# A change to a kernel

A Trainium2 kernel in raw Bass. Each change is traced through the code before it is run; then its result is given, and at the end why.

## The inputs

From the reference program:

~~~python
D_MODEL = 1024
BATCH = 1
SEQ = 256
DEPTH = 2
CHUNK = 64
MIX_WIDTH = D_MODEL
RWKV_HEADS = 8
RWKV_HEAD_DIM = 64
RWKV_WIDTH = RWKV_HEADS * RWKV_HEAD_DIM
DECAY_LORA = 64
ICL_LORA = 64
GATE_LORA = 128
RWKV_IN = 3 * RWKV_WIDTH + DECAY_LORA + ICL_LORA + GATE_LORA
RET_HEADS = 4
RET_QK_DIM = 64
RET_V_DIM = 128
RET_QK_WIDTH = RET_HEADS * RET_QK_DIM
RET_V_WIDTH = RET_HEADS * RET_V_DIM
RET_IN = 2 * RET_QK_WIDTH + 2 * RET_V_WIDTH
PROJ_WIDTH = RWKV_IN + RET_IN
D_FF = 2816
ROPE_BASE = 10000.0
NORM_EPS = 1e-6
LN_X_EPS = 64e-5
HEAD_DIM = 64
A_Q_HEADS = 8
A_KV_HEADS = 2
A_GROUP = A_Q_HEADS // A_KV_HEADS
WINDOW = 128
BLOCK = 128
ROPE_THETA = 500000.0
ROPE_DIM = HEAD_DIM // 4
A_WIDTH = A_Q_HEADS * HEAD_DIM
KV_WIDTH = A_KV_HEADS * HEAD_DIM
B_GROUPS = 8
B_GROUP_DIM = 64
B_WIDTH = B_GROUPS * B_GROUP_DIM
CHUNK_2 = 128
EVEN_IN_WIDTH = A_WIDTH + 2 * KV_WIDTH + 2 * B_WIDTH
EVEN_MIX_WIDTH = A_WIDTH + B_WIDTH
POOL_WINDOWS = (2, 4, 8, 16)
MEM_LEN = 256
def setup_inputs(seed=0):
    out = dict(first_inputs(seed))
    for name, value in second_inputs(seed + 1).items():
        if name != "x":
            out[name + "_2"] = value
    return out
def setup_inputs(seed=0):
    import zlib
    import numpy as np
    out = dict(_drawn_inputs(seed))
    spreads = {}
    factors = {'ln_x_b': 2.745,
     'l0_sinks_2': 8.0,
     'l0_sgu_ln_g_2': 2.97,
     'l0_sgu_ln_b_2': 8.0,
     'l1_ln3_b_2': 2.861}
    for name, (base, spread) in spreads.items():
        noise = np.random.default_rng([zlib.crc32(name.encode()), seed]).standard_normal(out[name].shape)
        drawn = base * np.exp(spread * noise) if base else spread * noise
        out[name] = __import__('jax').numpy.asarray(drawn.astype(out[name].dtype))
    for name, factor in factors.items():
        out[name] = (out[name] * factor).astype(out[name].dtype)
    return out
~~~

## The kernel

This version passes the check below. Parts that the changes do not touch are left out, as marked.

~~~python
from contextlib import ExitStack
import numpy as np
import concourse.bass as bass
from concourse import mybir
F32 = mybir.dt.float32
F32R = mybir.dt.float32r
BF16 = mybir.dt.bfloat16
I32 = mybir.dt.int32
ALU = mybir.AluOpType
ACT = mybir.ActivationFunctionType
AX = mybir.AxisListType
ds = bass.ds
P = 128
D = 1024
S = 256
NT = S // P
KB = D // P
DEPTH = 2
FF = 2816
CHUNK = 64
RH, RN = 8, 64
RW = RH * RN
LORA = 256
RWKV_IN = 3 * RW + LORA
RET_IN = 1536
PROJ = RWKV_IN + RET_IN
QCOL = RWKV_IN
VCOL = QCOL + 512
GCOL = VCOL + 512
RETH = 4
DECAY = -float(np.exp(-0.5))
GW = 416
STEPS_FFN = FF // P
TURNS_FFN = STEPS_FFN // 2
T_IDENT, T_CUMI, T_CUMX, T_TOT, T_LMASK, T_LEV, T_ROT, T_DIST = 0, 128, 256, 384, 392, 904, 1672, 1800
T_RES = T_DIST
T_DW = 384
T2 = T_DIST + RETH * T_DW
T_SWA, T_TRI, T_INV, T_LT = 0, 384, 512, 520
T2_SMALL = 536
T_POOL = T2 + T2_SMALL
T3 = T_POOL + 4 * NT * S
R_IOTA, R_BEFORE, R_ONE, R_KEY, R_ID, R_RANK = 0, 128, 256, 384, 400, 416
T3_WIDTH = 672
T_ALL = T3 + T3_WIDTH
ALPHA = (2.0 * DEPTH) ** 0.25
W0 = 448
QH, HD = 8, 64
SW = 384
SG = 8
XH = 4
NE = 16
TOP = 2
ND = 3
NL, NP = 5, 4
CAPS = tuple(-(-(TOP * S // rank) // 4) * 4 for rank in range(ND + 1, ND + NL + 1))
SLOT_AT = tuple(sum(CAPS[:i]) for i in range(NL + 1))
LARGE = SLOT_AT[NL]
SLOTS = LARGE + P * NP
HALF = P // 2
assert TOP * S // (ND + NL + 1) <= HALF and NE == ND + NL + 2 * NP
NB = NL + NP
ROWS = CAPS + (P,) * NP
BLOCK_AT = SLOT_AT + tuple(LARGE + P * (p + 1) for p in range(NP))
UNITS = KB * 4
PARTS = 12
PC = PARTS * NP
NSLOT = 5
NQ = PARTS * ND
TURNED = NB + 2 * ND
TURN_P, TURN_D = (6, 9, 12, 13), ((7, 8), (10, 11), (14, 15))
SILUS = NB + ND
SILU_P, SILU_D = (7, 8, 10, 12), (6, 9, 11)
HID_P, HID_D = (6, 8, 10, 11), (7, 9, 12)
CPS = ((0, 0), (3, 0), (0, 0), (3, 0), (2, 0), (0, 0), (2, 0), (1, 1), (0, 0), (3, 0), (0, 0), (3, 0),
       (2, 0), (0, 0), (0, 0), (3, 0), (0, 0), (1, 0), (0, 0), (1, 2), (0, 0), (3, 0), (2, 0), (0, 0),
# ... lines 77 to 84 stand in the diff
NRAW = 6
UB, GB = 4, 5
POOLS = (2, 4, 8, 16)
def tables():
    t = np.zeros((P, T_ALL), np.float64)
    j = np.arange(P)[:, None]
    i = np.arange(P)[None, :]
    same = j // CHUNK == i // CHUNK
    t[:, T_IDENT:T_IDENT + P] = j == i
    t[:, T_CUMI:T_CUMI + P] = DECAY * (same & (j <= i))
    t[:, T_CUMX:T_CUMX + P] = DECAY * (same & (j < i))
    t[:, T_TOT:T_TOT + 2] = DECAY * (j // CHUNK == np.arange(2)[None, :])
    for n in range(4):
        t[:, T_LMASK + n * P:T_LMASK + (n + 1) * P] = same & ((j < i) if n % 2 == 0 else (j <= i))
    for n in range(6):
        s = 2 ** n
        t[:, T_LEV + n * P:T_LEV + (n + 1) * P] = (j // (2 * s) == i // (2 * s)) & (j % (2 * s) < s) & (i % (2 * s) >= s)
    half = 32
    inv = (1.0 / (np.float32(10000.0) ** np.linspace(0.0, 1.0, half, dtype=np.float32))).astype(np.float32)
    for n in range(NT):
        ang = ((np.arange(P) + n * P).astype(np.float32)[:, None] * inv[None, :]).astype(np.float32).astype(np.float64)
        t[:, T_ROT + n * 32:T_ROT + (n + 1) * 32] = np.cos(ang)
        t[:, T_ROT + 64 + n * 32:T_ROT + 64 + (n + 1) * 32] = np.sin(ang)
    for h in range(RETH):
        lg = np.log(1.0 - 2.0 ** (-5.0 - h))
        for c0, js, qs in ((0, np.arange(P), np.arange(S)), (S, np.arange(P) + P, np.arange(P) + P)):
            w = np.exp(lg * np.abs(qs[None, :] - js[:, None])) * (js[:, None] // CHUNK <= qs[None, :] // CHUNK) / 8.0
            t[:, T_DIST + h * T_DW + c0:T_DIST + h * T_DW + c0 + len(qs)] = w
    q = np.arange(P)[:, None]
    t[:, T2:T2 + P] = np.where(i <= q, 0.0, -1e30)
    t[:, T2 + P:T2 + 2 * P] = np.where(i > q, 0.0, -1e30)
    t[:, T2 + 2 * P:T2 + 3 * P] = np.where(i <= q, 0.0, -1e30)
    t[:, T2 + T_TRI:T2 + T_TRI + P] = j <= i
    t[:, T2 + T_INV:T2 + T_INV + 8] = (np.float32(500000.0) ** (-(np.arange(8, dtype=np.float32) * 2.0 / 16))).astype(np.float32)
    t[:, T2 + T_LT:T2 + T_LT + 16] = [b < a for a in range(4) for b in range(4)]
    to = np.arange(S)[None, :]
    for g, win in enumerate(POOLS):
        for n in range(NT):
            js = np.arange(P)[:, None] + n * P
            c0 = T_POOL + (g * NT + n) * S
            t[:, c0:c0 + S] = ((js <= to) & (js > to - win)) / np.minimum(to + 1, win) - (js == to)
    r = t[:, T3:]
    r[:, R_IOTA:R_IOTA + P] = i
    r[:, R_BEFORE:R_BEFORE + P] = j < i
    r[:, R_ONE:R_ONE + P] = 1
    r[:, R_KEY:R_KEY + NE] = NE - 1 - np.arange(NE)
    r[:, R_ID:R_ID + NE] = np.arange(NE)
    r[:, R_RANK:R_RANK + NE * NE] = np.arange(NE * NE) // NE
    return t.astype(np.float32)
VEC_LAYER = 63
RSQ = 7
SPLIT_AT = (0, 1, 2, 1)
CR = 2
ORDER = (3, 4, 1, 2, 0, 5, 6, 7)
MIX_SLOT = (2, 0, 1)
OUT_CHUNKS = ((0, 2), (0, 3), (1, 2), (1, 3), (0, 0), (0, 1), (1, 0), (1, 1))
OUT_BANK = (2, 6)
TURN_OUT = (2, 3, 0, 1)
NORMS = 3 * DEPTH + 1
MASKS = ((0, 0), (1, 0), (0, 1), (1, 1)) + tuple((lev, hf) for lev in range(2, 6) for hf in range(2))
SHIFTS = 5
LAST_TURN = 20
POOL_GROUPS_AT = 40
def both_blocks(nc, A, out):
    ctx = ExitStack()
    with ctx:
        def sb(name, shape, dt=F32):
            return ctx.enter_context(nc.sbuf_tensor(name, shape, dt))
        def sem(name):
            return ctx.enter_context(nc.semaphore(name))
        PS = ctx.enter_context(nc.psum_tensor("PS", [P, 8, 512], F32))
        tab = sb("tab", [P, T_RES])
        x = sb("x", [P, NT, D])
        xn_at = nc.sbuf_base
        xn = sb("xn", [P, NT, D])
        xT_at = nc.sbuf_base
        xTh = sb("xTh", [P, KB, S], F32R)
        xTl = sb("xTl", [P, KB, S], F32R)
        solve_a = nc.alloc_sbuf_tensor_at("solve_a", [P, KB * S], F32, offset=xT_at)
        solve_b = nc.alloc_sbuf_tensor_at("solve_b", [P, KB * S], F32, offset=xT_at + 4 * KB * S)
# ... lines 165 to 289 left out
        iota, before, ones = (rt_tab[:, c0:c0 + P] for c0 in (R_IOTA, R_BEFORE, R_ONE))
# ... lines 291 to 345 left out
        group_out = sem("group_out")
# ... lines 347 to 427 left out
        pickT_psum = sem("pickT_psum")
        pickT_ready = sem("pickT_ready")
# ... lines 430 to 494 left out
        def _(sp):
# ... lines 496 to 521 left out
            def steps_split(steps):
                for m in range(2):
                    hold(sp, lo_done[m], steps + CR)
# ... lines 525 to 712 left out
        def _(act):
# ... lines 714 to 760 left out
            def experts(l):
# ... lines 762 to 802 left out
                for u in range(0, UNITS, 2):
                    act.wait_ge(gat_psum, UNITS * l + u + 1)
                    dst = xgh[:, u // 2] if u < 2 * KB else xgp[0][:, u // 2 - KB]
                    nc.scalar.activation(dst, PS[:, UNIT_BANKS[u % 6], 0:dst.shape[1]], ACT.Copy).then_inc(gat_hi, 1)
# ... lines 807 to 850 left out
            with act.Fori(0, DEPTH) as l:
# ... lines 852 to 871 left out
                def evac_in(n):
# ... lines 873 to 878 left out
                    last.then_inc(group_out, 1)
                def shift_rows(n):
                    cols = shift_cols(n)
                    act.wait_ge(group_out, 10 * l + n + 1 + CR)
# ... lines 883 to 924 left out
                act.wait_ge(group_out, 10 * l + 8 + CR)
# ... lines 926 to 976 left out
            def evac(n, dst, rooted=False):
                act.wait_ge(chunk_used, group_used(n))
                b = 2 * (n % 2)
                if rooted:
                    for t in range(NT):
                        last = nc.scalar.activation(dst[:, t], PS[:, b + t, 0:dst.shape[2]], ACT.Copy, scale=root[:, t:t + 1])
                    last.then_inc(group_out, 1)
                    return
                nc.scalar.activation(dst, PS[:, b:b + 2, 0:dst.shape[2]] if len(dst.shape) == 3 else PS[:, b:b + 2, :], ACT.Copy)\
                    .then_inc(group_out, 1)
            def evac_turned(n, dst, j):
                act.wait_ge(chunk_used, group_used(n))
                b = 2 * (n % 2)
                nc.scalar.activation(dst[:, 4 * j:4 * j + 4, :].rearrange("p k s -> p (k s)"), PS[:, b:b + 2, :].rearrange("p b n -> p (b n)"),
                                     ACT.Copy).then_inc(group_out, 1)
# ... lines 992 to 1002 left out
            for l in range(DEPTH):
# ... lines 1004 to 1007 left out
                if l == 0:
# ... lines 1009 to 1021 left out
                    act.wait_ge(group_out, n + CR)
# ... lines 1023 to 1099 left out
                for b in range(NB):
                    act.wait_ge(pickT_psum, (NB + 1) // 2 * l + b // 2 + 1)
                    nc.scalar.activation(pickT[0:ROWS[b], b], PS[0:ROWS[b], TURN_BANKS[b // 2], b % 2 * S:(b % 2 + 1) * S], ACT.Copy).then_inc(pickT_ready, 1)
# ... lines 1103 to 1108 left out
        def _(dve):
# ... lines 1110 to 1113 left out
            dve.sem_inc(hT_ready, CR)
            for m in range(3):
                dve.sem_inc(lo_done[m], CR)
# ... lines 1117 to 1191 left out
            with dve.Fori(0, DEPTH) as l:
# ... lines 1193 to 1225 left out
                for n in range(1, 8):
# ... lines 1227 to 1244 left out
                    if n == 6:
# ... lines 1246 to 1252 left out
                        dve.wait_ge(group_out, 10 * l + 6 + CR)
# ... lines 1254 to 1410 left out
                for j in range(2):
# ... lines 1412 to 1418 left out
                    TTop(xs, xs, PS[:, OUT_BANK[j]:OUT_BANK[j] + 2, :], ALU.add).then_inc(group_out, 1)
                    dve.wait_ge(group_out, 10 * l + 8 + j + 1 + CR)
# ... lines 1421 to 1450 left out
            def residual(n, k):
# ... lines 1452 to 1458 left out
                nc.vector.scalar_tensor_tensor(out=xs, in0=xs, scalar=ALPHA, in1=PS[:, 0:2, :], op0=ALU.mult, op1=ALU.add).then_inc(group_out, 1)
                dve.wait_ge(group_out, n + 1 + CR)
# ... lines 1461 to 1473 left out
                dve.sem_inc(group_out, 1)
# ... lines 1475 to 1478 left out
            def window_attention():
# ... lines 1480 to 1510 left out
                dve.wait_ge(group_out, 24 + CR)
# ... lines 1512 to 1599 left out
            def experts(l):
# ... lines 1601 to 1717 left out
                for u in range(1, UNITS, 2):
                    dve.wait_ge(gat_psum, UNITS * l + u + 1)
                    dst = xgl[:, u // 2] if u < 2 * KB else xgp[1][:, u // 2 - KB]
                    nc.vector.tensor_copy(dst, PS[:, UNIT_BANKS[u % 6], 0:dst.shape[1]]).then_inc(gat_lo, 1)
# ... lines 1722 to 1766 left out
            for l in range(DEPTH):
# ... lines 1768 to 1774 left out
                else:
# ... lines 1776 to 1779 left out
                    for j in range(2):
                        turn_scaled(16, pscale, range(2 * j, 2 * j + 2), 0)
                        dve.wait_ge(xT_dve, 4 * 16 + 2 * j + 2)
                        dve.sem_inc(group_out, 1)
# ... lines 1784 to 1803 left out
        def _(pe):
# ... lines 1805 to 1809 left out
            pe.sem_inc(group_out, CR)
# ... lines 1811 to 1814 left out
            def warm(count, bank=5):
                for _ in range(count):
                    mm(PS[:, bank, :], zero[:, 0:P], zero[:], start=True, stop=True)
            def turn_x(r, halves=False):
                for part in range(2):
                    pe.wait_ge(xn_ready, 2 * r + part + 1)
                    for k in range(4 * part, 4 * part + 4) if halves else range(KB):
                        for t in range(NT) if halves else (part,):
                            last = nc.tensor.transpose(PS[:, 4 + k // 2, (2 * (k % 2) + t) * P:(2 * (k % 2) + t + 1) * P], x[:, t, k * P:(k + 1) * P], ident)
                        if k % 2 and (halves or part):
                            last.then_inc(xT_psum, 1)
                    if part == 0:
                        warm(2, 0)
            def turn_rows(r, src=xn, wait=True):
                pe.wait_ge(xn_ready, 2 * r + 2)
                for b in range(4):
                    for n in range(4):
                        last = nc.tensor.transpose(PS[:, 4 + b, n * P:(n + 1) * P], src[:, n % 2, (2 * b + n // 2) * P:(2 * b + n // 2 + 1) * P], ident)
                    last.then_inc(xT_psum, 1)
                if wait:
                    turned(r)
            def turned(r):
                pe.wait_ge(xT_act, 4 * r + 4)
                hold(pe, xT_dve, 4 * r + 4)
            def gate_up_half(turn, j, m, r=None):
                pe.wait_ge(lo_done[m], 2 * turn + j + 1 + CR)
                if m == 0:
                    pe.wait_ge(hT_ready, 2 * turn + j + 1)
                for k in range(KB):
                    if r is not None and m == 0 and k % 2 == 0:
                        pe.wait_ge(xT_dve, 4 * r + k // 2 + 1)
                    out_, ks = PS[:, 4 + j, m * S:(m + 1) * S], slice(k * P, (k + 1) * P)
                    mm(out_, whi[:, m, ks], xTh[:, k, :], start=(k == 0), stop=False)
                    mm(out_, whi[:, m, ks], xTl[:, k, :], start=False, stop=False)
                    last = mm(out_, wlo[:, m, ks], xTh[:, k, :], start=False, stop=(k == KB - 1))
                last.then_inc(used[m], 1)
            def gate_up(turn, j, r=None):
                for m in range(2):
                    gate_up_half(turn, j, m, r)
            def down(turn, j, opens=False, ends=False):
                slot = 1 if ends else 2
                pe.wait_ge(lo_done[2], 2 * turn + j + 1 + CR)
                pe.wait_ge(hT_ready, 2 * turn + j + 1 + CR)
                for t in range(NT):
                    ts = slice(t * P, (t + 1) * P)
                    for n in range(2):
                        out_, ns = PS[:, 2 * t + n, :], slice(n * 512, (n + 1) * 512)
                        mm(out_, hTh[:, j, ts], whi[:, slot, ns], start=opens, stop=False, skip_group_check=True)
                        mm(out_, hTh[:, j, ts], wlo[:, slot, ns], start=False, stop=False, skip_group_check=True)
                        last = mm(out_, hTl[:, j, ts], whi[:, slot, ns], start=False, stop=False, skip_group_check=True)
                    if ends and t == 0:
                        last.then_inc(tile_done, 1)
                last.then_inc(used[2], 1)
            def step(turn, j):
                gate_up(turn + j, 1 - j)
                down(turn, j)
            def ffn(t0, r, ask):
                for b in range(4):
                    mm(PS[:, b, :], zero[:, 0:P], zero[:], start=True, stop=False, skip_group_check=True)
                gate_up(t0, 0, r)
                pe.wait_ge(rs_given, ask + 1)
                for t in range(NT):
                    last = mm(PS[:, 6, t * P:(t + 1) * P], root[:, t:t + 1].to_broadcast([P, P]), ident, start=True, stop=True)
                last.then_inc(root_spread, 1)
                with pe.Fori(0, TURNS_FFN - 1) as g:
                    for j in range(2):
                        step(t0 + g, j)
                step(t0 + TURNS_FFN - 1, 0)
                down(t0 + TURNS_FFN - 1, 1, ends=True)
            def count(l):
                pe.wait_ge(routed, 8 * l + 2)
                for t in range(NT):
                    last = mm(PS[:, UB, 0:NE], ones, sel[:, t * NE:(t + 1) * NE], start=(t == 0), stop=(t == 1))
                last.then_inc(rt_psum, 1)
            def position(l):
                pe.wait_ge(routed, 8 * l + 3)
                mm(PS[:, UB, 32:32 + NE], before, selr[:, 0:NE], start=True, stop=True)
                mm(PS[:, UB, 32 + NE:32 + 2 * NE], ones, selr[:, 0:NE], start=True, stop=False)
                mm(PS[:, UB, 32 + NE:32 + 2 * NE], before, selr[:, NE:2 * NE], start=False, stop=True).then_inc(rt_psum, 1)
            def gather(l):
# ... lines 1895 to 1900 stand in the diff
                                                       pick[:, t, BLOCK_AT[b]:BLOCK_AT[b + 1]].bitcast(F32), ident)
                        if b % 2 or b == NB - 1:
                            last.then_inc(pickT_psum, 1)
                mm(PS[:, UB, 64:64 + NE], zero[:, 0:P], zero[:, 0:NE], start=True, stop=False, skip_group_check=True)
                for i in range(NL):
                    for t in range(NT):
                        c = t * NE + ND + i
                        mm(PS[0:CAPS[i], UB, 64 + ND + i:65 + ND + i], pick[:, t, SLOT_AT[i]:SLOT_AT[i + 1]].bitcast(F32), wr[:, c:c + 1],
                           start=False, stop=False, skip_group_check=True)
                for p in range(NP):
                    for t in range(NT):
                        for e in range(2):
                            c, c0 = t * NE + ND + NL + 2 * p + e, LARGE + P * p + HALF * e
                            last = mm(PS[HALF * e:HALF * e + HALF, UB, 64 + ND + NL + p:65 + ND + NL + p], pick[:, t, c0:c0 + HALF].bitcast(F32), wr[:, c:c + 1],
                                      start=False, stop=False, skip_group_check=True)
                last.then_inc(rt_psum, 1)
                pe.wait_ge(xr_split, 2 * l + 2)
                for u in range(UNITS):
                    k, bank = u // 2 % KB, UNIT_BANKS[u % 6]
                    ks = slice(k * P, (k + 1) * P)
                    if u < 6:
                        pe.wait_ge(pickT_ready, NB * l + min(2 * u + 2, NB))
                    elif u % 2 == 0:
                        pe.wait_ge(gat_hi, UNITS // 2 * l + (u - 6) // 2 + 1)
                    else:
                        pe.wait_ge(gat_lo, UNITS // 2 * l + (u - 6) // 2 + 1)
                    if u < 2 * KB:
                        for t in range(NT):
                            last = mm(PS[:, bank, 0:LARGE], (xrh, xrl)[u % 2][:, t, ks], pick[:, t, 0:LARGE], start=(t == 0), stop=(t == 1))
                    else:
                        c0 = LARGE + u % 2 * 2 * P
                        for t in range(NT):
                            mm(PS[:, bank, 0:2 * P], xrh[:, t, ks], pick[:, t, c0:c0 + 2 * P], start=(t == 0), stop=False)
                            last = mm(PS[:, bank, 0:2 * P], xrl[:, t, ks], pick[:, t, c0:c0 + 2 * P], start=False, stop=(t == 1))
                    last.then_inc(gat_psum, 1)
                pe.wait_ge(pickT_ready, NB * (l + 1))
                pe.wait_ge(routed, 8 * l + 8)
            def experts(l):
                n = 0
                def up_or_gate(i, bank):
                    nonlocal n
                    C, c0 = CAPS[i], SLOT_AT[i]
                    for c in range(4):
                        pe.wait_ge(e_lo, NC * l + n + 1)
                        hi, lo = e_w(n)
                        for k in range(2):
                            kk_, ws = 2 * c + k, slice(k * 512, (k + 1) * 512)
                            mm(PS[0:C, bank, :], xgh[:, kk_, c0:c0 + C], hi[:, ws], start=(kk_ == 0), stop=False)
                            mm(PS[0:C, bank, :], xgh[:, kk_, c0:c0 + C], lo[:, ws], start=False, stop=False)
                            last = mm(PS[0:C, bank, :], xgl[:, kk_, c0:c0 + C], hi[:, ws], start=False, stop=(kk_ == KB - 1))
                        last.then_inc(e_used, 1)
                        n += 1
                def down_e(i):
                    nonlocal n
                    C = CAPS[i]
                    pe.wait_ge(eT_lo, (NL + 2 * ND) * l + i + 1)
                    if i:
                        pe.wait_ge(eo_lo, NB * l + i)
                    for c in range(4):
                        pe.wait_ge(e_lo, NC * l + n + 1)
                        hi, lo = e_w(n)
                        cs = slice(c * C, (c + 1) * C)
                        for b in range(2):
                            ws = slice(b * 512, (b + 1) * 512)
                            mm(PS[0:C, 6 + b, :], hThf[:, cs], hi[:, ws], start=(c == 0), stop=False, skip_group_check=True)
                            mm(PS[0:C, 6 + b, :], hThf[:, cs], lo[:, ws], start=False, stop=False, skip_group_check=True)
                            last = mm(PS[0:C, 6 + b, :], hTlf[:, cs], hi[:, ws], start=False, stop=(c == 3), skip_group_check=True)
                        last.then_inc(e_used, 1)
                        n += 1
                    assert n == down_end(i)
                def turn_e(i):
                    C = CAPS[i]
                    pe.wait_ge(e_h, SILUS * l + i + 1)
                    for f in range(4):
                        last = nc.tensor.transpose(PS[:, GB, f * C:(f + 1) * C], hrows[0:C, f * P:(f + 1) * P], ident[0:C, 0:C])
                    last.then_inc(eT_psum, 1)
                def scatter(i):
                    R = CAPS[i]
                    pe.wait_ge(eo_lo, NB * l + i + 1)
                    for t in range(NT):
# ... lines 1981 to 2091 left out
            def group(n, n4, ns, slot, width, at=SPLIT_AT, of=(xTh, xTl), r=None, tiles=False):
                pe.wait_ge(group_out, n + 1)
# ... lines 2094 to 2111 left out
            with pe.Fori(0, DEPTH) as l:
# ... lines 2113 to 2162 left out
                pe.wait_ge(group_out, 10 * l + 8 + CR)
# ... lines 2164 to 2329 left out
            def memory_values(n):
                nonlocal n4
                slot = n % 2
                pe.wait_ge(group_out, n + 1)
# ... lines 2334 to 2342 left out
            def group_turned(n, split, of=(xTh, xTl), r=None):
                nonlocal n4, ns
                slot = n % 2
                pe.wait_ge(group_out, n + 1)
# ... lines 2347 to 2370 left out
            for l in range(DEPTH):
# ... lines 2372 to 2378 left out
                if l == 0:
# ... lines 2380 to 2414 left out
                    pe.wait_ge(group_out, n + CR)
# ... lines 2416 to 2426 left out
                        mm(PS[:, 7, os_], pTw[:, h, 1], hid[:, 0, ks], start=True, stop=False)
                        last = mm(PS[:, 7, os_], pTw[:, h, 2], hid[:, 1, ks], start=False, stop=True)
                    last.then_inc(pv_psum, 1)
                    turn_rows(10, wait=False)
                    r = 11
                else:
                    pe.wait_ge(pool_in, 32)
                    pe.wait_ge(group_out, n + CR)
                    for k in range(KB):
                        for t in range(NT):
                            last = mm(PS[:, 4 + k // 2, (k % 2) * S:(k % 2 + 1) * S], hid1[:, t, k * P:(k + 1) * P], pool_t[:, k // 2, t],
                                      start=(t == 0), stop=(t == NT - 1))
                        if k % 2:
                            last.then_inc(xT_psum, 1)
                    turned(15)
                    for j in range(2):
                        pe.wait_ge(group_out, n + 1)
                        for g in range(2):
                            pe.wait_ge(chunk_lo, 4 * ns + 2 * j + g + 1 + 4)
                            for d in range(2):
                                for c in range(2):
                                    out_, k, ws = PS[:, 2 * j + g, d * S:(d + 1) * S], 2 * (2 * j + g) + c, slice(c * S + d * P, c * S + (d + 1) * P)
                                    mm(out_, whi[:, SPLIT_AT[2 * j + g], ws], xTh[:, k, :], start=(c == 0), stop=False)
                                    mm(out_, whi[:, SPLIT_AT[2 * j + g], ws], xTl[:, k, :], start=False, stop=False)
                                    last = mm(out_, wlo[:, SPLIT_AT[2 * j + g], ws], xTh[:, k, :], start=False, stop=(c == 1))
                            last.then_inc(chunk_used, 1)
                        pe.wait_ge(chunk_used, 4 * n4 + 2 * j + 2 + 4)
                        pe.sem_inc(xT_psum, 2)
                        n += 1
                    n4, ns = n4 + 1, ns + 1
                    r = 17
                for j in range(2):
                    group2(n + j, 512, r=(10, 16)[l] if j == 0 else None, tiles=j == 1)
                n += 2
                keep_busy(2)
                turn_x(r)
                for j in range(2):
                    group_turned(n + j, True, r=r if j == 0 else None)
                n += 2
                for h in range(XH):
                    pe.wait_ge(group_out, n - 1 + h // 2 + CR)
                    for t in range(NT):
                        for d in range(2):
                            last = mm(PS[:, 4 + h, t * S:(t + 1) * S], qT[:, 2 * h + d, t * P:(t + 1) * P], kT[:, 2 * h + d, :],
                                      start=(d == 0), stop=(d == 1))
                    last.then_inc(xs_psum, 1)
                for h in range(XH):
                    pe.wait_ge(xp_ready, XH * l + h + 1)
                    for m in range(NT):
                        for t in range(NT):
                            last = nc.tensor.transpose(PS[:, h, m * S + t * P:m * S + (t + 1) * P], px[:, 2 * h + t, m * P:(m + 1) * P], ident)
                    last.then_inc(xpT_psum, 1)
                for h in range(XH):
                    pe.wait_ge(xpT_ready, XH * l + h + 1)
                    for d in range(2):
                        for m in range(NT):
                            last = mm(PS[:, 4 + h, d * S:(d + 1) * S], vM[:, m, (2 * h + d) * P:(2 * h + d + 1) * P], pxT[:, h, m, :],
                                      start=(m == 0), stop=(m == NT - 1))
                    last.then_inc(xT_psum, 1)
                for j in range(2):
                    group2(n + j, 512, r=r + 1 if j == 0 else None, tiles=j == 1)
                keep_busy(2)
                turn_x(r + 2)
                pe.wait_ge(rw_split, 2)
                for k in range(KB):
                    out_, both = PS[0:2 * NE, 0, 0:S], rws[:, k].rearrange("p c e -> p (c e)")
                    if k % 2 == 0:
                        pe.wait_ge(xT_dve, 4 * (r + 2) + k // 2 + 1)
                    mm(out_, both, xTh[:, k, :], start=(k == 0), stop=False)
                    last = mm(out_, both, xTl[:, k, :], start=False, stop=(k == KB - 1))
                last.then_inc(rt_psum, 1)
                pe.wait_ge(routed, 8 * l + 1)
                for t in range(NT):
                    last = mm(PS[:, 6, t * NE:(t + 1) * NE], logitT[0:2 * NE, t * P:(t + 1) * P], twin[0:2 * NE], start=True, stop=True)
                last.then_inc(rt_psum, 1)
                if l == 0:
                    pe.wait_ge(mem_split, 2)
                    group_turned(34, True, (memh, meml))
                    group_turned(35, True, (memh, meml))
                    count(l)
# ... lines 2507 to 2513 stand in the diff
                    warm(18, 7)
                    position(l)
                    warm(8, 7)
                gather(l)
                experts(l)
                if l == 0:
                    keep_busy(3)
                    turn_x(14)
_INS = ["x", "ffn1_norm", "ffn1_w_gate", "ffn1_w_up", "ffn1_w_down", "mix_norm", "w_in", "shift_mu", "w0", "w_lora_up",
        "a0", "a_lora_up", "g_lora_up", "k_k", "k_a", "r_k", "ln_x_w", "ln_x_b", "w_out", "ffn2_norm", "ffn2_w_gate",
        "ffn2_w_up", "ffn2_w_down", "final_norm", "mem_2", "positions_2", "router_w_2", "router_bias_2",
        "l0_w_in_2", "l0_sinks_2", "l0_sgu_ln_g_2", "l0_sgu_ln_b_2", "l0_sgu_w_2", "l0_sgu_b_2", "l0_w_out_2",
        "l0_ln1_g_2", "l0_ln1_b_2", "l0_xq_2", "l0_xkv_2", "l0_xo_2", "l0_ln2_g_2", "l0_ln2_b_2", "l0_e_gate_2",
        "l0_e_up_2", "l0_e_down_2", "l0_ln3_g_2", "l0_ln3_b_2", "l1_w_in_2", "l1_pool_w_2", "l1_pool_scale_2",
        "l1_w_out_2", "l1_ln1_g_2", "l1_ln1_b_2", "l1_xq_2", "l1_xkv_2", "l1_xo_2", "l1_ln2_g_2", "l1_ln2_b_2",
        "l1_e_gate_2", "l1_e_up_2", "l1_e_down_2", "l1_ln3_g_2", "l1_ln3_b_2"]
def kernel(**inputs):
    import concourse.bacc as bacc
    from concourse.bass_utils import run_bass_kernel_spmd as run
    nc = bacc.Bacc("TRN2", target_bir_lowering=False, num_devices=1)
    arrays, args = {}, {}
    for name in _INS + ["tables"]:
        a = tables() if name == "tables" else np.ascontiguousarray(inputs[name])
        arrays[f"in_{name}_dram"] = a
        args[name] = nc.dram_tensor(f"in_{name}_dram", a.shape, mybir.dt.from_np(a.dtype), kind="ExternalInput").ap()
    out = nc.dram_tensor("out_0_dram", (1, S, D), F32, kind="ExternalOutput").ap()
    both_blocks(nc, args, out)
    r = run(nc, [arrays], core_ids=[0])
    return r.results[0]["out_0_dram"]
~~~

## The check

Each version is built for the chip and then run in the instruction-level simulator with its race detector on. The run must end, and the outputs must be finite and agree with the reference within bounds. A version can fail by a data race, a semaphore race, a deadlock, NaN or inf, wrong values, a read of memory that it has not written, or a refusal by the build. The simulator fills memory that was never written with NaN and refuses most reads of bytes that still belong to an earlier tile. The race detector takes semaphore waits and drains, with what follows from them, as order. Queue order serves between TensorE's matmuls and transposes, except in the row-tile case below; on another engine it does not order a compute instruction's write after an earlier compute instruction's read, whatever the distance. It also counts as data races, when nothing orders them, two engines on one PSUM bank and 32-partition quadrant, reads included; two matmuls from different row tiles of one tiling mode into one bank and quadrant; and two Pool instructions in which different Q7 cores both read or both write the same 16 partitions, the cores being counted from each operand's start partition. A wait on an engine's compute instruction covers its earlier compute instructions. Most reads of SBUF or PSUM bytes last written under another tensor's name are refused, padding included.

## Change 1, to the kernel above

~~~diff
--- before.py
+++ after.py
@@ -77,8 +77,8 @@
        (3, 0), (1, 0), (0, 0), (3, 0), (0, 0), (3, 0), (2, 0), (0, 1), (3, 0), (0, 0), (0, 0), (0, 0))
 FIRST_CP = tuple(sum(a + b for a, b in CPS[:q]) for q in range(NQ))
 TURN_Q, SCATTER_Q = (5, 14, 23, 31), (8, 18, 26, 34)
-UNIT_BANKS = (0, 1, 2, 3, 5, 6)
-TURN_BANKS = (0, 1, 2, 3, 5)
+UNIT_BANKS = (0, 1, 5, 2, 3, 6)
+TURN_BANKS = (0, 1, 5, 2, 3)
 NC = PARTS * (NL + ND)
 N_DENSE = PARTS * NL - 4
 PICKED = (NL, NL + 2, NB)
@@ -1895,6 +1895,8 @@
                 for part, end in enumerate(PICKED):
                     pe.wait_ge(routed, 8 * l + 5 + part)
                     for b in range(PICKED[part - 1] if part else 0, end):
+                        if l == 0 and b == 6:
+                            pe.wait_ge(group_out, 38 + CR)
                         for t in range(NT):
                             c0 = b % 2 * S + t * P
                             last = nc.tensor.transpose(PS[0:ROWS[b], TURN_BANKS[b // 2], c0:c0 + P],
@@ -2507,7 +2509,7 @@
                     group2(36, 512, (memh, meml))
                     position(l)
                     group2(37, 512, (memh, meml))
-                    pe.wait_ge(group_out, 38 + CR)
+                    pe.wait_ge(group_out, 37 + CR)
                 else:
                     warm(26, 7)
                     count(l)
~~~

### Trace

1. Hunks in order.
 - `UNIT_BANKS` goes from (0,1,2,3,5,6) to (0,1,5,2,3,6), which moves the PSUM banks of the gather units on TensorE, ScalarE and VectorE.
 - `TURN_BANKS` goes from (0,1,2,3,5) to (0,1,5,2,3), which moves the pick transposes and ScalarE's `pickT` copy.
 - `gather` gains `pe.wait_ge(group_out, 38 + CR)` at `l == 0 and b == 6`.
 - The wait before `gather(0)` drops from 40 to 39.

2. What does 39 cover? `CR` is 2 and `pe.sem_inc(group_out, CR)` seeds the count. Each evacuated group adds one, so 39 means groups 0..36 are out and 40 adds group 37. The printed `evac` has `b = 2 * (n % 2)`: group 36 fills banks 0,1 and group 37 fills banks 2,3. After 39, banks 0,1 are free and 2,3 may still be under evacuation.

3. Transposes at l=0. NB = 9 and PICKED = (5,7,9), so the parts cover b = 0..4, 5..6 and 7..8.
 - b=0,1 use bank 0 and b=2,3 use bank 1, both freed by 39.
 - b=4,5 use bank 5, which group 37 does not touch.
 - b=6,7 use bank 2 and b=8 uses bank 3.
 The loop does reach b=6, in part 1, and its wait for 40 stands before the `for t` loop. The first write to bank 2 therefore comes after group 37's evacuation, and bank 3 follows it on the same queue.

4. Is bank 5 free earlier than before? It was used at b=8 after `routed` 8l+7; now it is used at b=4 after 8l+5. Its printed previous writer is `turn_x(r + 2)`, on banks 4..7. The router loop waits at k=0,2,4,6 on `xT_dve` up to 4(r+2)+4, so VectorE's reads are complete. Whether a ScalarE read is ordered through it depends on the omitted split. However, the `turned` pair is likewise skipped by `gate_up_half`, which rewrites bank 5 after its own chain, and the router result already passes `routed` 8l+1. `count` and `position` use UB = 4, the logits use bank 6, and `warm(…, 7)` uses bank 7. No printed reader of bank 5 remains between these points.

5. ScalarE's copy. For b it waits `pickT_psum` at 5l + b//2 + 1 and reads `TURN_BANKS[b // 2]`. PE increments after b=1,3,5,7,8. Copy b=4 waits for 3 and reads bank 5; copy b=6 waits for 4 and reads bank 2; copy b=8 waits for 5 and reads bank 3. Both sides index the same tuple.

6. Can the first six units overwrite a bank before its copy? The wait is 9l + min(2u+2, 9).
 - u=0: 2 copies, bank 0. u=1: 4 copies, bank 1.
 - u=2: 6 copies (b=0..5), bank 5, holding b=4,5.
 - u=3: 8 copies, bank 2, holding b=6,7.
 - u=4: 9 copies, bank 3, holding b=8. u=5: 9, bank 6.
 The two tuples moved together, so every wait matches its bank.

7. Steady units. u=8 has u%6 = 2, bank 5, and waits `gat_hi` 16l+2, which is the copy of u=2 (the second even unit). u=9 uses bank 2 and waits `gat_lo` 16l+2, the copy of u=3. u=31 uses bank 1 and waits `gat_lo` 16l+13, the copy of u=25. The period stays six with parity preserved, so each bank keeps one evacuating engine: 0,5,3 ScalarE and 1,2,6 VectorE.

8. Tail into `experts`. Last units: 26 bank 5, 27 bank 2, 28 bank 3, 29 bank 6, 30 bank 0, 31 bank 1. Bank 5 (GB) is now finished at `gat_hi` 14 rather than 15, which only eases a gate product there. Bank 2 moves from ScalarE's 14th to VectorE's 14th, and bank 3 from VectorE's 14th to ScalarE's 15th. The `gat_hi` and `gat_lo` waits before scatter or pair products in banks 2,3 are left out. Banks 0,1 still need both counts at 16, so any user of banks 0..3 together is covered.

9. Could the moved wait hang? By b=6 PE has issued all of group 37, so its evacuation needs nothing later from PE unless ScalarE placed it behind `pickT` copies. Those need `pickT_psum` 5, after the wait in both versions; such an order would already have stopped the earlier code. At l=1 there is no wait; banks 1..3 were released before `turn_x(r + 2)` through `xn_ready`, and bank 0, which the router product writes after it, through `routed` 8l+1, regardless of their order.

10. Semaphore ambiguity: PE waits 38 inside `group2(37)` by `n + 1`, then 39, then 40, rising one group at a time. The evacuations of 36 and 37 are not printed at their call site, but the printed `evac` is ScalarE's, in queue order.

11. The riskiest new access is the b=6 transpose into bank 2 at l=0, closed by the new wait for 40. Remaining doubt lies in the omitted expert waits on banks 2,3. The forecast is a pass.

Verdict before the run: it passes the check (chance of passing: 88 in 100).

### Result

The version passed the check.

## Why change 1 passed

A near version failed with a data race:

~~~text
PsumBankConflict: PSUM bank conflict (core 0): PE WRITE(PS) and the earlier Activation READ(PS) both use PSUM bank 2, partitions 0-31, and nothing orders them: the earlier instruction is Activation instruction #804 and engine PE is only synchronized with Activation instructions through #802.
Prior Instruction I-4117 : ACT Activation wait:S[pickT_psum]>=4 out=[dt.float32r@pickT_58_set+1792:[[2304, 128], [1, 256]]] in=[dt.float32@PS_set+1280:[[4096, 128], [1, 256]], 0, 1, 0] func=ActivationFunctionType.Copy  update:S[pickT_ready]++1
[cut]
~~~

From that version to this one:

~~~diff
--- before.py
+++ after.py
@@ -78,5 +78,5 @@
 FIRST_CP = tuple(sum(a + b for a, b in CPS[:q]) for q in range(NQ))
 TURN_Q, SCATTER_Q = (5, 14, 23, 31), (8, 18, 26, 34)
-UNIT_BANKS = (0, 1, 2, 3, 5, 6)
+UNIT_BANKS = (0, 1, 5, 2, 3, 6)
 TURN_BANKS = (0, 1, 5, 2, 3)
 NC = PARTS * (NL + ND)
~~~

Moving `TURN_BANKS` to (0, 1, 5, 2, 3) puts b=6,7 in bank 2, and the riskiest reuse is a gather unit overwriting a bank whose `pickT` copies are unfinished. The guard is `pe.wait_ge(pickT_ready, NB * l + min(2 * u + 2, NB))`, which covers each bank's copies here because both tuples agree on their first five entries. Here u=2 waits for six copies and writes bank 5 (b=4,5). Then u=3 waits for eight and writes bank 2 (b=6,7), and u=4 waits for nine and writes bank 3 (b=8).

The near version kept `UNIT_BANKS = (0, 1, 2, 3, 5, 6)`, so u=2 wrote bank 2 after six copies. Its message names the ACT read at `PS_set+1280`, which is bank 2, second half, going to `pickT_58_set+1792` = 7 × 256, so b=7. It waits `pickT_psum` >= 4. PE was synchronized only through #802, likely the b=5 copy, and the reader is #804. The message does not print the PE write's unit; u=2 follows from the code. The rule comes from the message, and the PSUM skill page says the same: two engines on one bank and quadrant need order.

The earlier start at 39 is covered by `pe.wait_ge(group_out, 38 + CR)` before the b=6 transpose: banks 0, 1 and 5 go first, and 2 and 3 wait for group 37.

On a chip. No chip run of this version is shown, and a pass in the simulator leaves that open.

The trace in hindsight. The forecast was right, and step 6 decided it: it runs the six first units against the copies and finds the exact match that the near version lacks. Steps 2 and 3 justify the moved wait, on the printed `evac`.

Step 9 is false in "Those need `pickT_psum` 5, after the wait in both versions". Only b=8 needs 5. Copies b=0..5 need 1 to 3, and those increments now precede the new wait; b=6,7 need 4, the first increment after it. The step's conclusion still stands: in the old code every one of these increments came after the wait for 40, so its pass already puts group 37's evacuation ahead of all the `pickT` copies, and the change does not touch ScalarE's order.

Step 2's call sites, step 4's last readers of bank 5, step 8's waits on banks 2 and 3 and step 9's `xn_ready` claim rest on left-out lines. The pass settles them for the simulator only.

To carry over. When a PSUM bank order is permuted and a counted wait guards the reuse, list for each new writer which copies its count covers and check that every copy of its bank is among them; when a wait is moved later, check that the banks used before it are not those it guards.
